# A change to a kernel

A Trainium2 kernel in raw Bass. Each change is traced through the code before it is run; then its result is given, and at the end why.

## The inputs

From the reference program:

~~~python
D_MODEL = 1024
BATCH = 1
SEQ = 512
DEPTH = 1
D_MIX = D_MODEL
RET_HEADS = 4
RET_WIDTH = D_MIX // 2
RET_HEAD_DIM = RET_WIDTH // RET_HEADS
RET_CHUNK = 128
ROPE_BASE = 10000.0
SGU_GROUPS = 4
SGU_WIDTH = D_MIX - RET_WIDTH
SGU_GROUP_DIM = SGU_WIDTH // SGU_GROUPS
SGU_CHUNK = 128
IN_COLS = 4 * RET_WIDTH + 2 * SGU_WIDTH
N_EXPERT_GROUPS = 4
EXPERTS_PER_GROUP = 8
TOP_K = 2
EXPERT_FF = D_MODEL // 4
ROUTER_BIAS_SCALE = 0.01
EPS = 1e-6
kernel_name = 'hybrid_retention_sgu_hmoe_block'
_drawn_inputs = setup_inputs
def setup_inputs(seed: int = 0) -> dict:
    key = jax.random.key(seed)
    ks = jax.random.split(key, 17)
    G, E, F = N_EXPERT_GROUPS, EXPERTS_PER_GROUP, EXPERT_FF
    nrm = jax.random.normal
    return {
        'x': nrm(ks[0], (BATCH, SEQ, D_MODEL), jnp.float32),
        'positions': jnp.broadcast_to(jnp.arange(SEQ, dtype=jnp.int32), (BATCH, SEQ)),
        'norm_mix_gain': 1.0 + 0.02 * nrm(ks[1], (DEPTH, D_MODEL), jnp.float32),
        'w_in': nrm(ks[2], (DEPTH, D_MODEL, IN_COLS), jnp.float32) * D_MODEL ** -0.5,
        'ret_gn_gain': 1.0 + 0.02 * nrm(ks[3], (DEPTH, RET_WIDTH), jnp.float32),
        'sgu_norm_gain': 1.0 + 0.02 * nrm(ks[4], (DEPTH, SGU_WIDTH), jnp.float32),
        'sgu_w': nrm(ks[5], (DEPTH, SGU_GROUPS, SGU_CHUNK, SGU_CHUNK), jnp.float32) * SGU_CHUNK ** -0.5,
        'sgu_b': 1.0 + 0.1 * nrm(ks[6], (DEPTH, SGU_GROUPS, SGU_CHUNK), jnp.float32),
        'w_out': nrm(ks[7], (DEPTH, D_MIX, D_MODEL), jnp.float32) * D_MIX ** -0.5,
        'norm_ffn_gain': 1.0 + 0.02 * nrm(ks[8], (DEPTH, D_MODEL), jnp.float32),
        'w_router_group': nrm(ks[9], (DEPTH, D_MODEL, G), jnp.float32) * D_MODEL ** -0.5,
        'b_router_group': ROUTER_BIAS_SCALE * nrm(ks[10], (DEPTH, G), jnp.float32),
        'w_router_expert': nrm(ks[11], (DEPTH, G, D_MODEL, E), jnp.float32) * D_MODEL ** -0.5,
        'b_router_expert': ROUTER_BIAS_SCALE * nrm(ks[12], (DEPTH, G, E), jnp.float32),
        'w_expert_gate_up': nrm(ks[13], (DEPTH, G, E, D_MODEL, F), jnp.float32) * D_MODEL ** -0.5,
        'w_expert_up': nrm(ks[14], (DEPTH, G, E, D_MODEL, F), jnp.float32) * D_MODEL ** -0.5,
        'w_expert_down': nrm(ks[15], (DEPTH, G, E, F, D_MODEL), jnp.float32) * F ** -0.5,
        'final_norm_gain': 1.0 + 0.02 * nrm(ks[16], (D_MODEL,), jnp.float32),
    }
def setup_inputs(seed=0):
    import zlib
    import numpy as np
    out = dict(_drawn_inputs(seed))
    spreads = {}
    factors = {'ret_gn_gain': 8.933,
     'sgu_norm_gain': 11.403,
     'b_router_group': 11.735,
     'b_router_expert': 18.801,
     'final_norm_gain': 8.176,
     'norm_ffn_gain': 2.748}
    for name, (base, spread) in spreads.items():
        noise = np.random.default_rng([zlib.crc32(name.encode()), seed]).standard_normal(out[name].shape)
        drawn = base * np.exp(spread * noise) if base else spread * noise
        out[name] = __import__('jax').numpy.asarray(drawn.astype(out[name].dtype))
    for name, factor in factors.items():
        out[name] = (out[name] * factor).astype(out[name].dtype)
    return out
~~~

## The kernel

This version passes the check below. Parts that the changes do not touch are left out, as marked.

~~~python
from contextlib import ExitStack
import numpy as np
import concourse.bass as bass
from concourse import mybir
P = 128
F32 = mybir.dt.float32
F32R = mybir.dt.float32r
F16 = mybir.dt.float16
I32 = mybir.dt.int32
U32 = mybir.dt.uint32
ALU = mybir.AluOpType
ACT = mybir.ActivationFunctionType
AX = mybir.AxisListType.X
D = 1024
S = 512
NT = S // P
ND = D // P
H = 4
DH = 128
HALF = DH // 2
R = H * DH
NB_IN = 6
NB = NB_IN + 2
G = 4
EPG = 8
NE = G * EPG
FF = 256
NF = FF // P
TOPK = 2
WIN = 64
RANKS = S
NWIN = RANKS // WIN
UNUSED = 2048
NPAIR = NE // 2
EPS = 1e-6
ROPE_BASE = 10000.0
NEG = -3.0e38
MAGIC = 1.5 * 2.0 ** 23
PI_BELOW = 3.1415925
TWO_PI = (6.28125, 4059 * 2.0 ** -21, 2 * np.pi - 6.28125 - 4059 * 2.0 ** -21)
RAW = 4
RING = 6
GP = RING // 2
NGROUP = NPAIR // GP
LAST = NPAIR - GP * (NGROUP - 1)
SMALL = 16 * 15
BLOCK_COL = [1, 0, 2, 5, 4, 3]
KB, QB, VB, VSB, UB, GB = range(6)
STEPS = [(b, k) for b in range(NB_IN) for k in range(ND)] + \
        [(NB_IN + c, k) for c in range(2) for k in (4, 5, 6, 7, 0, 1, 2, 3)]
NSTEP = len(STEPS)
C_ID, C_CAUSAL = 0, 128
C_QD, C_KD, C_CD, C_FREQ, C_I32, C_EPS = 256, 260, 264, 268, 332, 364
C_N = 368
H_BEFORE, H_ONES, H_PLACE, H_BASE, H_ROW = 0, 128, 256, 384, 416
H_N = H_ROW + TOPK * NT * 2
# ... lines 57 to 77 left out
class Banks:
    def __init__(self, banks, full, read):
        self.banks, self.full, self.read, self.order = banks, full, read, {}
    def add(self, item):
        self.order[item] = len(self.order)
    def turn(self, item):
        return self.order[item] % len(self.banks), self.order[item] // len(self.banks)
    def bank(self, item):
        return self.banks[self.turn(item)[0]]
    def filled(self, item):
        return self.full[self.turn(item)[0]]
    def done(self, item):
        return self.read[self.turn(item)[0]]
    def wait_free(self, eng, item):
        i, before = self.turn(item)
        if before:
            eng.wait_ge(self.read[i], before)
    def wait_full(self, eng, item):
        i, before = self.turn(item)
        eng.wait_ge(self.full[i], before + 1)
    def wait_read(self, eng, item):
        i, before = self.turn(item)
        eng.wait_ge(self.read[i], before + 1)
class Chain:
    def __init__(self, eng, sem):
        self.eng, self.sem, self.n = eng, sem, 0
    def __call__(self, ins):
        ins.then_inc(self.sem, 1)
        self.n += 1
    def settle(self):
        self.eng.wait_ge(self.sem, self.n)
INPUTS = ["x", "positions", "norm_mix_gain", "w_in", "ret_gn_gain", "sgu_norm_gain", "sgu_w", "sgu_b",
          "w_out", "norm_ffn_gain", "w_router_group", "b_router_group", "w_router_expert",
          "b_router_expert", "w_expert_gate_up", "w_expert_up", "w_expert_down", "final_norm_gain"]
def flat(ap):
    return ap.rearrange("p a b c -> p (a b c)")
def build(nc, A, out):
    ctx = ExitStack()
    with ctx:
        at = {"next": 0}
        base = (nc.sbuf_base + 63) // 64 * 64
        def place(name, shape, dt, offset):
            return nc.alloc_sbuf_tensor_at("sb_" + name, list(shape), dt, offset=base + offset)
        def sb(name, shape, dt=F32):
            size = int(np.prod(shape[1:])) * (2 if dt == F16 else 4)
            t = place(name, shape, dt, at["next"])
            at["next"] += (size + 31) // 32 * 32
            return t
        def psum(name):
            return ctx.enter_context(nc.psum_tensor("ps_" + name, [P, 512], F32))
        def sem(name):
            return ctx.enter_context(nc.semaphore(name))
        KiB = 1024
# ... lines 131 to 143 left out
        gnaggr = sb("gnaggr", [P, NT, H, 2])
        gnrs = sb("gnrs", [P, 2, NT, H])
        vss = sb("vss", [P, 3, NT, G])
        actT = sb("actT", [P, 2, NF, WIN])
        silu_g = sb("silu_g", [P, 2, NF, WIN])
        crowded = sb("crowded", [P, 1], I32)
        most = sb("most", [P, 1])
        gsub = sb("gsub", [P, NT, G])
# ... lines 152 to 167 left out
        pairs = sb("pairs", [P, NT, TOPK, NE], F16)
# ... lines 169 to 180 left out
        hx = place("hx", [P, NT, D], F32, arena + 4 * KiB)
        xsT = place("xsT", [P, ND, P], F32, arena + 4 * KiB)
        ysb = place("ysb", [P, D], F32, arena + 8 * KiB)
        at["next"] = arena + 24 * KiB
        ring = at["next"]
        slot_size = 24 * KiB
        wg = [place(f"wg{i}", [P, ND, FF], F32, ring + slot_size * i) for i in range(RING)]
        wu = [place(f"wu{i}", [P, ND, FF], F32, ring + slot_size * i + 8 * KiB) for i in range(RING)]
        wd = [place(f"wd{i}", [P, NF, D], F32, ring + slot_size * i + 16 * KiB) for i in range(RING)]
        rows = ring + slot_size
        krow = place("krow", [P, NT, H, DH], F32, rows)
        vrow = place("vrow", [P, NT, H, DH], F32, rows + 8 * KiB)
# ... lines 193 to 225 left out
        bk = [psum(f"bank{i}") for i in range(8)]
        hx_rows = nc.dram_tensor("hx_rows", [S, D], F32).ap()
        y_rows = nc.dram_tensor("y_rows", [TOPK * S, D], F32).ap()
# ... lines 229 to 270 left out
        s_xsT = sem("window_halves_ready")
        s_auxf = [sem(f"aux_bank_full{i}") for i in range(2)]
        s_auxr = [sem(f"aux_bank_read{i}") for i in range(2)]
        s_mainf = [sem(f"main_bank_full{i}") for i in range(6)]
        s_mainr = [sem(f"main_bank_read{i}") for i in range(6)]
        s_wgu = [sem(f"gate_up_weights_loaded{i}") for i in range(RING)]
        s_wd = [sem(f"down_weights_loaded{i}") for i in range(RING)]
        s_gu = sem("gate_up_done")
        s_silu = sem("silu_made")
        s_act = sem("activation_made")
        s_down = sem("down_done")
        s_yl = sem("expert_rows_left_half_made")
        s_yr = sem("expert_rows_right_half_made")
        s_yout = sem("expert_rows_stored")
        g_w = sem("general_weights_loaded")
# ... lines 286 to 291 left out
        g_xsT = sem("general_halves_ready")
        g_gu = sem("general_gate_up_done")
        g_silu = sem("general_silu_made")
        g_act = sem("general_activation_made")
        g_down = sem("general_down_done")
        g_yl = sem("general_rows_left_half_made")
        g_yr = sem("general_rows_right_half_made")
        g_yout = sem("general_rows_stored")
# ... lines 300 to 331 left out
        for _, item in beside:
            if item[0] not in ("logits", "ranks"):
                aux.add(item)
        def heads(bank):
            return bank[:, :].rearrange("p (h d) -> p h d", h=H)
        ident = const[:, C_ID:C_ID + P]
        causal = const[:, C_CAUSAL:C_CAUSAL + P]
        before = consth[:, H_BEFORE:H_BEFORE + P]
        ones = consth[:, H_ONES:H_ONES + P]
        def along(ap, n):
            return ap.unsqueeze(1).broadcast_to([P, n, ap.shape[1]])
        def spread(ap, n):
            return ap.unsqueeze(len(ap.shape)).broadcast_to([*ap.shape, n])
        w_gate = A["w_expert_gate_up"].rearrange("l g e (p k) f -> (l g e) p k f", p=P)
        w_up = A["w_expert_up"].rearrange("l g e (p k) f -> (l g e) p k f", p=P)
        w_down = A["w_expert_down"].rearrange("l g e (p j) n -> (l g e) p j n", p=P)
        def one(ap, e):
            return ap[bass.ds(e, 1)].squeeze(0) if not isinstance(e, int) else ap[e]
        block = ctx.enter_context(nc.Block())
        def at_least(eng, sem, i, mul, add):
            if isinstance(i, int):
                if mul * i + add > 0:
                    eng.wait_ge(sem, mul * i + add)
            else:
                eng.wait_ge(sem, i * mul + add)
        def group_loop(eng, group):
            group(0, GP)
            with eng.Fori(1, NGROUP - 1) as r:
                group(r, GP)
            group(NGROUP - 1, LAST)
        def comes(r, q):
            return not isinstance(r, int) or GP * r + q < NPAIR
        def if_crowded(eng):
            eng.wait_ge(s_crowd, 1)
            return eng.If(eng.value_load(crowded[0:1, 0:1], min_val=0, max_val=1) >= 1)
        def gate_up_bank(s):
            return bk[s % 2][:, 0:2 * NF * WIN].rearrange("p (c w) -> p c w", w=WIN)
        down_bank = [bk[2], bk[3]]
        ids_bank = bk[4]
        half_bank = [bk[6], bk[7]]
        def wait_step(eng, g):
            if g % ND == ND - 1:
                main.wait_full(eng, (STEPS[g][0], NT - 1))
            else:
                eng.wait_ge(s_step, g + 1 - g // ND)
        def tokens(t):
            return slice(t * P, (t + 1) * P)
        def half_rows(half):
            return slice(4 * half, 4 * half + 4)
        @block.sync
        def _(sp):
            for t in range(NT):
                sp.dma_start(x[:, t, :], A["x"][0, tokens(t), :]).then_inc(s_x[t], 16)
            def gate_up(slot, e, *sems):
                sp.dma_start(wg[slot][:], one(w_gate, e)).then_inc(sems[0], 16)
                sp.dma_start(wu[slot][:], one(w_up, e)).then_inc(sems[0], 16)
            def down(slot, e, sem):
                sp.dma_start(wd[slot][:], one(w_down, e)).then_inc(sem, 16)
            for g, (b, k) in enumerate(STEPS):
                if g >= RAW:
# ... lines 392 to 398 left out
                if g == 8:
                    gate_up(0, 0, s_wgu[0])
                    down(0, 0, s_wd[0])
                if g == 57:
                    aux.wait_read(sp, ("mT", NT - 2, 0))
                    aux.wait_read(sp, ("mT", NT - 1, 0))
                if g in (57, 60):
                    sp.dma_start(wg[1 + g // 60][:], one(w_gate, 1 + g // 60)
                                 ).then_inc(s_wgu[1 + g // 60], 16)
                if g in (58, 61):
                    sp.dma_start(wu[1 + g // 60][:], one(w_up, 1 + g // 60)
                                 ).then_inc(s_wgu[1 + g // 60], 16)
                if g == 59:
                    down(1, 1, s_wd[1])
            down(2, 2, s_wd[2])
            main.wait_full(sp, (NB - 1, NT - 1))
            gate_up(4, 4, s_wgu[4])
            for t in range(NT):
                sp.wait_ge(s_hx, t + 1)
                sp.dma_start(hx_rows[tokens(t), :], hx[:, t, :]).then_inc(s_hxout, 16)
            down(4, 4, s_wd[4])
            sp.wait_ge(s_xs, 16)
            main.wait_full(sp, ("logits",))
            for slot in (3, 5):
                gate_up(slot, slot, s_wgu[slot])
                down(slot, slot, s_wd[slot])
            def group(r, slots):
                for slot in range(slots):
                    e = r * RING + (slot + RING)
                    at_least(sp, s_gu, r, RING, slot + 1)
                    gate_up(slot, e, s_wgu[slot])
                    at_least(sp, s_down, r, RING, slot + 1)
                    down(slot, e, s_wd[slot])
            group(0, RING)
            with sp.Fori(1, NGROUP - 1) as r:
                group(r, RING)
            group(NGROUP - 1, 2 * LAST - RING)
            sp.wait_ge(s_down, NE)
            with if_crowded(sp):
                gate_up(0, 0, g_w)
                down(0, 0, g_w)
                with sp.Fori(1, NE) as e:
                    sp.wait_ge(g_down, e * NWIN)
                    gate_up(0, e, g_w)
                    down(0, e, g_w)
            sp.wait_ge(s_yout, 16 * NPAIR)
            with if_crowded(sp):
                sp.wait_ge(g_yout, 16 * NE * NWIN)
# ... lines 447 to 454 left out
        def _(act):
            small = [0]
            def load(dst, src, slow=False):
                act.dma_start(dst, src, allow_slow_non_contiguous=slow).then_inc(s_small, 16)
                small[0] += 16
# ... lines 460 to 476 left out
            def sum_squares(t, kind, scratch):
                if kind + t:
                    act.wait_ge(s_ss, NT * (kind // 2) + t)
                act.activation(scratch, x[:, t, :], ACT.Square,
                               accum_out=stat[:, 3 * kind, t:t + 1]).then_inc(s_ss, 1)
            def half_squares(t, half):
                if NT * half + t:
                    act.wait_ge(s_hss, NT * half + t)
                act.activation(wide[:], x[:, t, half * R:(half + 1) * R], ACT.Square,
                               accum_out=half_ss[:, half, t:t + 1]).then_inc(s_hss, 1)
            def deviation(kind, t, squares, bias):
                act.activation(stat[:, 3 * kind + 1, t], squares, ACT.Sqrt, scale=1.0 / D, bias=bias
                               ).then_inc(s_sd, 1)
            eps = const[:, C_EPS:C_EPS + 1]
            def w_high(g):
                b, k = STEPS[g]
                act.wait_ge(s_raw[g % RAW], 16 * (g // RAW + 1))
                if g >= RAW:
                    wait_step(act, g - RAW)
                    act.wait_ge(s_wlo, g - RAW + 1)
                act.activation(w_hi[:, g % RAW, :], w_raw[:, g % RAW, :], ACT.Copy,
                               scale=gmix[:, k:k + 1] if b < NB_IN else 1.0).then_inc(s_whi, 1)
            def read_aux(item, dst):
                aux.wait_full(act, item)
                act.activation(dst, heads(aux.bank(item)), ACT.Copy).then_inc(aux.done(item), 1)
            def transposed_high(name, dst, t, half):
                item = (name, t, half)
                aux.wait_full(act, item)
                act.activation(dst[:, half_rows(half), tokens(t)], heads(aux.bank(item)),
                               ACT.Copy).then_inc(s_thi, 1)
            def rows(b, dst, func):
                for t in range(NT):
                    main.wait_full(act, (b, t))
                    act.activation(dst[:, t, :], main.bank((b, t))[:, :], func
                                   ).then_inc(main.done((b, t)), 1)
# ... lines 512 to 576 left out
            act.activation(gexp[:], gsub[:], ACT.Exp).then_inc(s_exp, 1)
            act.wait_ge(s_arg, 2)
            act.activation(e2[:], esub[:], ACT.Exp).then_inc(s_exp, 1)
            def silu(r, s):
                at_least(act, s_gu, r, RING, s + 1)
                at_least(act, s_act, r, RING, s - 1)
                act.activation(silu_g[:, s % 2], gate_up_bank(s)[:, 0:NF, :], ACT.Silu
                               ).then_inc(s_silu, 1)
            def y_left(r, q):
                at_least(act, s_down, r, RING, 2 * q + 2)
                at_least(act, s_yout, r, 16 * GP, 16 * q)
                act.activation(ysb[:, 0:R], down_bank[0][:, :], ACT.Copy).then_inc(s_yl, 1)
            def group(r, pairs):
                for q in range(pairs):
                    silu(r, 2 * q + 1)
                    if comes(r, q + 1):
                        silu(r, 2 * q + 2)
                    y_left(r, q)
            silu(0, 0)
            group_loop(act, group)
            with if_crowded(act):
                act.wait_ge(s_yout, 16 * NPAIR)
                with act.Fori(0, NE * NWIN) as n:
                    act.wait_ge(g_gu, n + 1)
                    act.activation(silu_g[:, 0], gate_up_bank(0)[:, 0:NF, :], ACT.Silu
                                   ).then_inc(g_silu, 1)
                    act.wait_ge(g_down, n + 1)
                    act.activation(ysb[0:WIN, 0:R], down_bank[0][0:WIN, :], ACT.Copy
                                   ).then_inc(g_yl, 1)
                    act.wait_ge(g_yout, n * 16 + 16)
# ... lines 607 to 612 left out
        def _(pool):
# ... lines 614 to 637 left out
            def gather(dst, rows, sem):
                pool.indirect_dma_start(
                    out=dst, out_offset=None, in_=hx_rows[:, :],
                    in_offset=bass.IndirectOffsetOnAxis(ap=rows, axis=0),
                    bounds_check=S - 1, oob_is_err=False).then_inc(sem, 16)
            def scatter(src, rows, sem):
                pool.indirect_dma_start(
                    out=y_rows[:, :], out_offset=bass.IndirectOffsetOnAxis(ap=rows, axis=0),
                    in_=src, in_offset=None,
                    bounds_check=TOPK * S - 1, oob_is_err=False).then_inc(sem, 16)
            def gather_pair(r, q):
                at_least(pool, s_rowof, r, GP, q + 1)
                at_least(pool, s_tr, r, 2 * GP, 2 * q)
                pool.sem_inc(s_turn, 1)
                gather(xs[:], row_of[:, q % GP, 0:1], s_xs)
            def scatter_pair(r, q):
                at_least(pool, s_yl, r, GP, q + 1)
                at_least(pool, s_yr, r, GP, q + 1)
                pool.sem_inc(s_turn, 1)
                scatter(ysb[:], row_of[:, q % GP, 1:2], s_yout)
# ... lines 658 to 660 left out
            gather_pair(0, 1)
            def group(r, pairs):
                for q in range(pairs):
                    if comes(r, q + 2):
                        gather_pair(r, q + 2)
                    scatter_pair(r, q)
            group_loop(pool, group)
            with if_crowded(pool):
                pool.wait_ge(s_yout, 16 * NPAIR)
                with pool.Fori(0, NE * NWIN) as n:
                    pool.wait_ge(g_rowof, n + 1)
# ... lines 672 to 679 left out
        def _(dve):
            own = Chain(dve, c_dve)
            def rstd(kind, t, sds):
                dve.wait_ge(s_sd, sds)
                return dve.reciprocal(stat[:, 3 * kind + 2, t], stat[:, 3 * kind + 1, t])
            def rstd_of(kind, t):
                return stat[:, 3 * kind + 2, t:t + 1]
            def w_low(g):
                b, k = STEPS[g]
                dve.wait_ge(s_whi, g + 1)
                dst, raw, high = w_lo[:, g % RAW, :], w_raw[:, g % RAW, :], w_hi[:, g % RAW, :]
                if b < NB_IN:
                    ins = dve.scalar_tensor_tensor(dst, raw, gmix[:, k:k + 1], high.bitcast(F32),
                                                   ALU.mult, ALU.subtract)
                else:
                    ins = dve.tensor_tensor(dst, raw, high.bitcast(F32), ALU.subtract)
                ins.then_inc(s_wlo, 1)
            made = [0]
            def transposed_low(name, hi, lo, t, half):
                item = (name, t, half)
                made[0] += 1
                dve.wait_ge(s_thi, made[0])
                at = (slice(None), half_rows(half), tokens(t))
                dve.tensor_tensor(lo[at], heads(aux.bank(item)), hi[at].bitcast(F32), ALU.subtract
                                  ).then_inc(aux.done(item), 1)
            def normalise(t):
                dve.tensor_scalar(hrow[:, t % 2, :], x[:, t, :], rstd_of(0, t), None, ALU.mult
                                  ).then_inc(s_h, 1)
# ... lines 708 to 757 left out
            def mask(n):
                aux.wait_full(dve, ("scores", n))
                dve.tensor_tensor(scT[:, n % 2], heads(aux.bank(("scores", n))), along(causal, H),
                                  ALU.mult).then_inc(aux.done(("scores", n)), 1)
            def next_state(n):
                aux.wait_full(dve, ("kv", n))
                kv, decay = heads(aux.bank(("kv", n))), spread(const[:, C_CD:C_CD + H], DH)
                if n:
                    own(dve.tensor_tensor(kvt[:], kv, state[:, n % 2], ALU.add))
                    own.settle()
                    kv = kvt[:]
                dve.tensor_tensor(state[:, (n + 1) % 2], kv, decay, ALU.mult
                                  ).then_inc(aux.done(("kv", n)), 1)
            def variance(n):
                aux.wait_read(dve, ("o", n))
                for h in range(H):
                    own(dve.bn_stats(gnstat[:, n, h, :], orow[:, n, h, :]))
                own.settle()
                for h in range(H):
                    ins = dve.bn_aggr(gnaggr[:, n, h, :], gnstat[:, n, h, :])
                    if n == NT - 1 and h == H - 1:
                        ins.then_inc(s_gnv, 1)
            def gate_tokens(t):
                item = ("gating", t)
                aux.wait_full(dve, item)
                main.wait_read(dve, (UB, t))
                for g in range(G):
                    u = urow[:, t, g * P:(g + 1) * P]
                    ins = dve.scalar_tensor_tensor(u, aux.bank(item)[:, g * P:(g + 1) * P],
                                                   bsgu[:, g:g + 1], u, ALU.add, ALU.mult)
                ins.then_inc(aux.done(item), 1)
            def residual(c):
                for t in range(NT):
                    item = (NB_IN + c, t)
                    main.wait_full(dve, item)
                    part = x[:, t, c * R:(c + 1) * R]
                    dve.tensor_tensor(part, main.bank(item)[:, :], part, ALU.add
                                      ).then_inc(main.done(item), 1)
# ... lines 796 to 853 left out
            residual(1)
            rstd(1, slice(0, NT), 1 + NT).then_inc(s_rstd, 1)
            dve.wait_ge(s_rstd, 1)
            main.wait_full(dve, ("logits",))
# ... lines 858 to 903 left out
            def one_hots(width, src, sem):
                for t in range(NT):
                    for pick in range(TOPK):
                        ins = dve.tensor_scalar(onehot[:, pick, t, 0:width],
                                                consth[:, H_PLACE:H_PLACE + width],
                                                src[:, t, pick:pick + 1], None, ALU.is_equal)
                ins.then_inc(sem, 1)
            def hot(r, q):
                first = isinstance(r, int) and GP * r + q == 0
                at_least(dve, s_moved, r, GP, q)
                at_least(dve, s_ids, r, GP, q)
                src = place_of if first else place_on
                one_hots(P, src, s_hot)
                at_least(dve, s_hot, r, GP, q + 1)
                dve.tensor_scalar(place_on[:], src[:], -2.0 * RANKS, None, ALU.add
                                  ).then_inc(s_moved, 1)
            def row_numbers(r, q):
                at_least(dve, s_ids, r, GP, q + 1)
                at_least(dve, s_yout, r, 16 * GP, 16 * (q - GP + 1))
                dve.tensor_scalar(row_of[:, q % GP, :], ids_bank[:, 0:2], float(UNUSED), None, ALU.add
                                  ).then_inc(s_rowof, 1)
# ... lines 925 to 929 left out
            own.settle()
            dve.tensor_scalar(crowded[:], most[:], float(WIN), None, ALU.is_gt).then_inc(s_crowd, 1)
            dve.wait_ge(s_exp, 2)
            own(dve.tensor_reduce(gden[:], gexp[:], AX, ALU.add))
# ... lines 934 to 940 left out
            def gained(half, width, sem):
                ps = half_bank[half][:, 0:4 * P].rearrange("p (k w) -> p k w", k=4)[:, :, 0:width]
                dve.tensor_tensor(xsT[:, half_rows(half), 0:width], ps,
                                  spread(gffn_s[:, half_rows(half)], width), ALU.mult).then_inc(sem, 1)
            def gained_pair(r, q):
                at_least(dve, s_gu, r, RING, 2 * q)
                for half in range(2):
                    at_least(dve, s_tr, r, 2 * GP, 2 * q + half + 1)
                    gained(half, P, s_xsT)
            def multiply(r, s):
                at_least(dve, s_silu, r, RING, s + 1)
                at_least(dve, s_down, r, RING, s - 1)
                dve.tensor_tensor(actT[:, s % 2], silu_g[:, s % 2], gate_up_bank(s)[:, NF:2 * NF, :],
                                  ALU.mult).then_inc(s_act, 1)
            def y_right(r, q):
                at_least(dve, s_down, r, RING, 2 * q + 2)
                at_least(dve, s_yout, r, 16 * GP, 16 * q)
                dve.tensor_copy(ysb[:, R:D], down_bank[1][:, :]).then_inc(s_yr, 1)
            def group(r, pairs):
                for q in range(pairs):
                    multiply(r, 2 * q + 1)
                    if comes(r, q + 1):
                        gained_pair(r, q + 1)
                    if comes(r, q + 2):
                        hot(r, q + 2)
                        row_numbers(r, q + 2)
                    if comes(r, q + 1):
                        multiply(r, 2 * q + 2)
                    y_right(r, q)
            gained_pair(0, 0)
            multiply(0, 0)
            group_loop(dve, group)
            with if_crowded(dve):
                dve.wait_ge(s_yout, 16 * NPAIR)
                dve.tensor_copy(place_on[:], place_of[:]).then_inc(g_moved, 1)
                with dve.Fori(0, NE * NWIN) as n:
# ... lines 977 to 984 left out
                    for half in range(2):
                        dve.wait_ge(g_tr, n * 2 + (half + 1))
                        gained(half, WIN, g_xsT)
                    dve.wait_ge(g_silu, n + 1)
                    dve.tensor_tensor(actT[:, 0], silu_g[:, 0], gate_up_bank(0)[:, NF:2 * NF, :],
                                      ALU.mult).then_inc(g_act, 1)
                    dve.wait_ge(g_down, n + 1)
                    dve.tensor_copy(ysb[0:WIN, R:D], down_bank[1][0:WIN, :]).then_inc(g_yr, 1)
                    dve.wait_ge(g_yout, n * 16 + 16)
            dve.wait_ge(s_gain, 16)
            def finish(t):
                own(rstd(2, slice(t, t + 1), 2 + NT + t))
                own.settle()
                dve.scalar_tensor_tensor(outrow[:, t, :], x[:, t, :], rstd_of(2, t), gain_row[:],
                                         ALU.mult, ALU.mult).then_inc(s_out, 1)
# ... lines 1000 to 1010 left out
        def _(pe):
            def transposes(item, chunks, last=None):
                for i, chunk in enumerate(chunks):
                    ins = pe.transpose(aux.bank(item)[:, i * P:(i + 1) * P], chunk, ident)
                ins.then_inc(aux.filled(item), 1)
            def every_kth(row, half):
                cols = row[:].rearrange("p (q k) -> p k q", k=ND)
                return [cols[:, 4 * half + i, :] for i in range(4)]
            def head_products(item, left, right):
                for h in range(H):
                    ins = pe.matmul(aux.bank(item)[:, h * P:(h + 1) * P], left(h), right(h),
                                    start=True, stop=True)
                ins.then_inc(aux.filled(item), 1)
# ... lines 1024 to 1108 left out
            def step(g):
# ... lines 1110 to 1113 left out
                for t in range(NT):
                    if g == NB_IN * ND or g == NB_IN * ND + 4:
                        aux.wait_read(pe, ("mT", t, int(g == NB_IN * ND)))
                    if first:
                        main.wait_free(pe, (b, t))
# ... lines 1119 to 1138 left out
            def row_sums(width, sem):
                for pick in range(TOPK):
                    for t in range(NT):
                        c = H_ROW + 2 * (NT * pick + t)
                        ins = pe.matmul(ids_bank[0:width, 0:2], onehot[:, pick, t, 0:width],
                                        consth[:, c:c + 2], start=(pick + t == 0),
                                        stop=(pick == TOPK - 1 and t == NT - 1))
                ins.then_inc(sem, 1)
            def window_halves(sem):
                for half in range(2):
                    for i, cols in enumerate(every_kth(xs, half)):
                        ins = pe.transpose(half_bank[half][:, i * P:(i + 1) * P], cols, ident)
                    ins.then_inc(sem, 1)
            def gate_up(slot, first, bank):
                for w, c in ((wg[slot], 0), (wu[slot], NF)):
                    for f in range(NF):
                        for k in range(ND):
                            ins = pe.matmul(bank[:, c + f, :], w[:, k, f:FF:NF],
                                            xsT[:, k, first:first + WIN],
                                            start=(k == 0), stop=(k == ND - 1))
                return ins
            def down(slot, acts, first):
                for c in range(2):
                    for f in range(NF):
                        ins = pe.matmul(down_bank[c][first:first + WIN, :], acts[:, f, :],
                                        wd[slot][:, f, c * R:(c + 1) * R],
                                        start=(f == 0), stop=(f == NF - 1))
                return ins
            def pair_rows(r, q):
                at_least(pe, s_hot, r, GP, q + 1)
                at_least(pe, s_rowof, r, GP, q)
                row_sums(P, s_ids)
            def pair_halves(r, q):
                at_least(pe, s_xs, r, 16 * GP, 16 * (q + 1))
                at_least(pe, s_xsT, r, 2 * GP, 2 * q)
                window_halves(s_tr)
            def expert_gate_up(r, s):
                slot = s % RING
                if s % 2 == 0:
                    at_least(pe, s_xsT, r, 2 * GP, s + 2)
                at_least(pe, s_wgu[slot], r, 32, 32 * (s // RING + 1))
                at_least(pe, s_act, r, RING, s - 1)
                gate_up(slot, s % 2 * WIN, gate_up_bank(s)).then_inc(s_gu, 1)
            def expert_down(r, s):
                slot = s % RING
                at_least(pe, s_wd[slot], r, 16, 16 * (s // RING + 1))
                at_least(pe, s_act, r, RING, s + 1)
                if s % 2 == 0:
                    at_least(pe, s_yl, r, GP, s // 2)
                    at_least(pe, s_yr, r, GP, s // 2)
                down(slot, actT[:, s % 2], s % 2 * WIN).then_inc(s_down, 1)
            def group(r, pairs):
                for q in range(pairs):
                    expert_gate_up(r, 2 * q + 1)
                    if comes(r, q + 1):
                        pair_halves(r, q + 1)
                    expert_down(r, 2 * q)
                    if comes(r, q + 2):
                        pair_rows(r, q + 2)
                    if comes(r, q + 1):
                        expert_gate_up(r, 2 * q + 2)
                    expert_down(r, 2 * q + 1)
            pair_rows(0, 0)
            pair_rows(0, 1)
            pair_halves(0, 0)
            pe.wait_ge(s_crowd, 1)
            expert_gate_up(0, 0)
            group_loop(pe, group)
            with if_crowded(pe):
                pe.wait_ge(s_yl, NPAIR)
                pe.wait_ge(s_yr, NPAIR)
                with pe.Fori(0, NE) as e:
                    with pe.Fori(0, NWIN) as w:
# ... lines 1212 to 1215 left out
                        window_halves(g_tr)
                        pe.wait_ge(g_xsT, n * 2 + 2)
                        pe.wait_ge(g_w, e * 48 + 48)
                        gate_up(0, 0, gate_up_bank(0)).then_inc(g_gu, 1)
                        pe.wait_ge(g_act, n + 1)
                        down(0, actT[:, 0], 0).then_inc(g_down, 1)
                        pe.wait_ge(g_yl, n + 1)
                        pe.wait_ge(g_yr, n + 1)
def kernel(**inputs):
    from concourse import bacc
    from concourse.bass_utils import run_bass_kernel_spmd
    nc = bacc.Bacc("TRN2", target_bir_lowering=False, num_devices=1)
    wide, half = constants()
    arrays = {"in_" + n: np.ascontiguousarray(inputs[n]) for n in INPUTS}
    arrays["in_constants"], arrays["in_constants_half"] = wide, half
    A = {n[3:]: nc.dram_tensor(n, a.shape, mybir.dt.from_np(a.dtype), kind="ExternalInput").ap()
         for n, a in arrays.items()}
    out = nc.dram_tensor("out", (1, S, D), F32, kind="ExternalOutput").ap()
    build(nc, A, out)
    r = run_bass_kernel_spmd(nc, [arrays], core_ids=[0])
    return r.results[0]["out"]
~~~

## The check

Each version is built for the chip and then run in the instruction-level simulator with its race detector on. The run must end, and the outputs must be finite and agree with the reference within bounds. A version can fail by a data race, a semaphore race, a deadlock, NaN or inf, wrong values, a read of memory that it has not written, or a refusal by the build. The simulator fills memory that was never written with NaN and refuses most reads of bytes that still belong to an earlier tile.

## Change 1, to the kernel above

~~~diff
--- before.py
+++ after.py
@@ -144,8 +144,9 @@
         gnaggr = sb("gnaggr", [P, NT, H, 2])
         gnrs = sb("gnrs", [P, 2, NT, H])
         vss = sb("vss", [P, 3, NT, G])
-        actT = sb("actT", [P, 2, NF, WIN])
-        silu_g = sb("silu_g", [P, 2, NF, WIN])
+        actT = sb("actT", [P, NF, P])
+        silu_g = sb("silu_g", [P, FF])
+        acts = sb("acts", [P, FF])
         crowded = sb("crowded", [P, 1], I32)
         most = sb("most", [P, 1])
         gsub = sb("gsub", [P, NT, G])
@@ -184,8 +185,7 @@
         at["next"] = arena + 24 * KiB
         ring = at["next"]
         slot_size = 24 * KiB
-        wg = [place(f"wg{i}", [P, ND, FF], F32, ring + slot_size * i) for i in range(RING)]
-        wu = [place(f"wu{i}", [P, ND, FF], F32, ring + slot_size * i + 8 * KiB) for i in range(RING)]
+        wgu = [place(f"wgu{i}", [P, ND, 2, FF], F32, ring + slot_size * i) for i in range(RING)]
         wd = [place(f"wd{i}", [P, NF, D], F32, ring + slot_size * i + 16 * KiB) for i in range(RING)]
         rows = ring + slot_size
         krow = place("krow", [P, NT, H, DH], F32, rows)
@@ -273,11 +273,13 @@
         s_auxr = [sem(f"aux_bank_read{i}") for i in range(2)]
         s_mainf = [sem(f"main_bank_full{i}") for i in range(6)]
         s_mainr = [sem(f"main_bank_read{i}") for i in range(6)]
-        s_wgu = [sem(f"gate_up_weights_loaded{i}") for i in range(RING)]
-        s_wd = [sem(f"down_weights_loaded{i}") for i in range(RING)]
+        s_wgu = [sem(f"gate_up_weights_loaded{q}") for q in range(GP)]
+        s_wd = [sem(f"down_weights_loaded{q}") for q in range(GP)]
         s_gu = sem("gate_up_done")
         s_silu = sem("silu_made")
         s_act = sem("activation_made")
+        s_at = sem("activation_transposed")
+        s_actT = sem("transposed_activation_ready")
         s_down = sem("down_done")
         s_yl = sem("expert_rows_left_half_made")
         s_yr = sem("expert_rows_right_half_made")
@@ -293,6 +295,8 @@
         g_gu = sem("general_gate_up_done")
         g_silu = sem("general_silu_made")
         g_act = sem("general_activation_made")
+        g_at = sem("general_activation_transposed")
+        g_actT = sem("general_transposed_activation_ready")
         g_down = sem("general_down_done")
         g_yl = sem("general_rows_left_half_made")
         g_yr = sem("general_rows_right_half_made")
@@ -364,8 +368,7 @@
         def if_crowded(eng):
             eng.wait_ge(s_crowd, 1)
             return eng.If(eng.value_load(crowded[0:1, 0:1], min_val=0, max_val=1) >= 1)
-        def gate_up_bank(s):
-            return bk[s % 2][:, 0:2 * NF * WIN].rearrange("p (c w) -> p c w", w=WIN)
+        gate_up_bank, act_bank = bk[0], bk[1]
         down_bank = [bk[2], bk[3]]
         ids_bank = bk[4]
         half_bank = [bk[6], bk[7]]
@@ -382,9 +385,13 @@
         def _(sp):
             for t in range(NT):
                 sp.dma_start(x[:, t, :], A["x"][0, tokens(t), :]).then_inc(s_x[t], 16)
-            def gate_up(slot, e, *sems):
-                sp.dma_start(wg[slot][:], one(w_gate, e)).then_inc(sems[0], 16)
-                sp.dma_start(wu[slot][:], one(w_up, e)).then_inc(sems[0], 16)
+            def gate(slot, e, sem):
+                sp.dma_start(wgu[slot][:, :, 0, :], one(w_gate, e)).then_inc(sem, 16)
+            def up(slot, e, sem):
+                sp.dma_start(wgu[slot][:, :, 1, :], one(w_up, e)).then_inc(sem, 16)
+            def gate_up(slot, e, sem):
+                gate(slot, e, sem)
+                up(slot, e, sem)
             def down(slot, e, sem):
                 sp.dma_start(wd[slot][:], one(w_down, e)).then_inc(sem, 16)
             for g, (b, k) in enumerate(STEPS):
@@ -402,38 +409,41 @@
                 if g == 57:
                     aux.wait_read(sp, ("mT", NT - 2, 0))
                     aux.wait_read(sp, ("mT", NT - 1, 0))
-                if g in (57, 60):
-                    sp.dma_start(wg[1 + g // 60][:], one(w_gate, 1 + g // 60)
-                                 ).then_inc(s_wgu[1 + g // 60], 16)
-                if g in (58, 61):
-                    sp.dma_start(wu[1 + g // 60][:], one(w_up, 1 + g // 60)
-                                 ).then_inc(s_wgu[1 + g // 60], 16)
+                    gate(1, 1, s_wgu[0])
+                if g == 58:
+                    up(1, 1, s_wgu[0])
                 if g == 59:
-                    down(1, 1, s_wd[1])
-            down(2, 2, s_wd[2])
+                    down(1, 1, s_wd[0])
+                if g == 60:
+                    gate(2, 2, s_wgu[1])
+                if g == 61:
+                    up(2, 2, s_wgu[1])
+            down(2, 2, s_wd[1])
             main.wait_full(sp, (NB - 1, NT - 1))
-            gate_up(4, 4, s_wgu[4])
+            gate_up(4, 4, s_wgu[2])
             for t in range(NT):
                 sp.wait_ge(s_hx, t + 1)
                 sp.dma_start(hx_rows[tokens(t), :], hx[:, t, :]).then_inc(s_hxout, 16)
-            down(4, 4, s_wd[4])
+            down(4, 4, s_wd[2])
             sp.wait_ge(s_xs, 16)
             main.wait_full(sp, ("logits",))
             for slot in (3, 5):
-                gate_up(slot, slot, s_wgu[slot])
-                down(slot, slot, s_wd[slot])
-            def group(r, slots):
-                for slot in range(slots):
-                    e = r * RING + (slot + RING)
-                    at_least(sp, s_gu, r, RING, slot + 1)
-                    gate_up(slot, e, s_wgu[slot])
-                    at_least(sp, s_down, r, RING, slot + 1)
-                    down(slot, e, s_wd[slot])
-            group(0, RING)
+                gate_up(slot, slot, s_wgu[slot // 2])
+                down(slot, slot, s_wd[slot // 2])
+            def group(r, pairs):
+                for q in range(pairs):
+                    e = r * RING + (2 * q + RING)
+                    at_least(sp, s_gu, r, GP, q + 1)
+                    for i in range(2):
+                        gate_up(2 * q + i, e + i, s_wgu[q])
+                    at_least(sp, s_down, r, GP, q + 1)
+                    for i in range(2):
+                        down(2 * q + i, e + i, s_wd[q])
+            group(0, GP)
             with sp.Fori(1, NGROUP - 1) as r:
-                group(r, RING)
-            group(NGROUP - 1, 2 * LAST - RING)
-            sp.wait_ge(s_down, NE)
+                group(r, GP)
+            group(NGROUP - 1, LAST - GP)
+            sp.wait_ge(s_down, NPAIR)
             with if_crowded(sp):
                 gate_up(0, 0, g_w)
                 down(0, 0, g_w)
@@ -577,28 +587,23 @@
             act.activation(gexp[:], gsub[:], ACT.Exp).then_inc(s_exp, 1)
             act.wait_ge(s_arg, 2)
             act.activation(e2[:], esub[:], ACT.Exp).then_inc(s_exp, 1)
-            def silu(r, s):
-                at_least(act, s_gu, r, RING, s + 1)
-                at_least(act, s_act, r, RING, s - 1)
-                act.activation(silu_g[:, s % 2], gate_up_bank(s)[:, 0:NF, :], ACT.Silu
-                               ).then_inc(s_silu, 1)
+            def silu(r, q):
+                at_least(act, s_gu, r, GP, q + 1)
+                act.activation(silu_g[:], gate_up_bank[:, 0:FF], ACT.Silu).then_inc(s_silu, 1)
             def y_left(r, q):
-                at_least(act, s_down, r, RING, 2 * q + 2)
+                at_least(act, s_down, r, GP, q + 1)
                 at_least(act, s_yout, r, 16 * GP, 16 * q)
                 act.activation(ysb[:, 0:R], down_bank[0][:, :], ACT.Copy).then_inc(s_yl, 1)
             def group(r, pairs):
                 for q in range(pairs):
-                    silu(r, 2 * q + 1)
-                    if comes(r, q + 1):
-                        silu(r, 2 * q + 2)
+                    silu(r, q)
                     y_left(r, q)
-            silu(0, 0)
             group_loop(act, group)
             with if_crowded(act):
                 act.wait_ge(s_yout, 16 * NPAIR)
                 with act.Fori(0, NE * NWIN) as n:
                     act.wait_ge(g_gu, n + 1)
-                    act.activation(silu_g[:, 0], gate_up_bank(0)[:, 0:NF, :], ACT.Silu
+                    act.activation(silu_g[0:WIN, :], gate_up_bank[0:WIN, 0:FF], ACT.Silu
                                    ).then_inc(g_silu, 1)
                     act.wait_ge(g_down, n + 1)
                     act.activation(ysb[0:WIN, 0:R], down_bank[0][0:WIN, :], ACT.Copy
@@ -943,32 +948,34 @@
                 dve.tensor_tensor(xsT[:, half_rows(half), 0:width], ps,
                                   spread(gffn_s[:, half_rows(half)], width), ALU.mult).then_inc(sem, 1)
             def gained_pair(r, q):
-                at_least(dve, s_gu, r, RING, 2 * q)
+                at_least(dve, s_gu, r, GP, q)
                 for half in range(2):
                     at_least(dve, s_tr, r, 2 * GP, 2 * q + half + 1)
                     gained(half, P, s_xsT)
-            def multiply(r, s):
-                at_least(dve, s_silu, r, RING, s + 1)
-                at_least(dve, s_down, r, RING, s - 1)
-                dve.tensor_tensor(actT[:, s % 2], silu_g[:, s % 2], gate_up_bank(s)[:, NF:2 * NF, :],
-                                  ALU.mult).then_inc(s_act, 1)
+            def multiply(r, q):
+                at_least(dve, s_silu, r, GP, q + 1)
+                dve.tensor_tensor(acts[:], silu_g[:], gate_up_bank[:, FF:2 * FF], ALU.mult
+                                  ).then_inc(s_act, 1)
+            def transposed_acts(r, q):
+                at_least(dve, s_at, r, GP, q + 1)
+                dve.tensor_copy(actT[:], act_bank[:, 0:NF * P].rearrange("p (j w) -> p j w", j=NF)
+                                ).then_inc(s_actT, 1)
             def y_right(r, q):
-                at_least(dve, s_down, r, RING, 2 * q + 2)
+                at_least(dve, s_down, r, GP, q + 1)
                 at_least(dve, s_yout, r, 16 * GP, 16 * q)
                 dve.tensor_copy(ysb[:, R:D], down_bank[1][:, :]).then_inc(s_yr, 1)
             def group(r, pairs):
                 for q in range(pairs):
-                    multiply(r, 2 * q + 1)
+                    if comes(r, q + 2):
+                        hot(r, q + 2)
+                    multiply(r, q)
+                    if comes(r, q + 2):
+                        row_numbers(r, q + 2)
+                    transposed_acts(r, q)
                     if comes(r, q + 1):
                         gained_pair(r, q + 1)
-                    if comes(r, q + 2):
-                        hot(r, q + 2)
-                        row_numbers(r, q + 2)
-                    if comes(r, q + 1):
-                        multiply(r, 2 * q + 2)
                     y_right(r, q)
             gained_pair(0, 0)
-            multiply(0, 0)
             group_loop(dve, group)
             with if_crowded(dve):
                 dve.wait_ge(s_yout, 16 * NPAIR)
@@ -986,8 +993,11 @@
                         dve.wait_ge(g_tr, n * 2 + (half + 1))
                         gained(half, WIN, g_xsT)
                     dve.wait_ge(g_silu, n + 1)
-                    dve.tensor_tensor(actT[:, 0], silu_g[:, 0], gate_up_bank(0)[:, NF:2 * NF, :],
+                    dve.tensor_tensor(acts[0:WIN, :], silu_g[0:WIN, :], gate_up_bank[0:WIN, FF:2 * FF],
                                       ALU.mult).then_inc(g_act, 1)
+                    dve.wait_ge(g_at, n + 1)
+                    dve.tensor_copy(actT[:], act_bank[:, 0:NF * P].rearrange("p (j w) -> p j w", j=NF)
+                                    ).then_inc(g_actT, 1)
                     dve.wait_ge(g_down, n + 1)
                     dve.tensor_copy(ysb[0:WIN, R:D], down_bank[1][0:WIN, :]).then_inc(g_yr, 1)
                     dve.wait_ge(g_yout, n * 16 + 16)
@@ -1149,20 +1159,27 @@
                     for i, cols in enumerate(every_kth(xs, half)):
                         ins = pe.transpose(half_bank[half][:, i * P:(i + 1) * P], cols, ident)
                     ins.then_inc(sem, 1)
-            def gate_up(slot, first, bank):
-                for w, c in ((wg[slot], 0), (wu[slot], NF)):
-                    for f in range(NF):
-                        for k in range(ND):
-                            ins = pe.matmul(bank[:, c + f, :], w[:, k, f:FF:NF],
-                                            xsT[:, k, first:first + WIN],
-                                            start=(k == 0), stop=(k == ND - 1))
+            def gate_up(slots):
+                for k in range(ND):
+                    for i, slot in enumerate(slots):
+                        half = slice(i * WIN, (i + 1) * WIN)
+                        ins = pe.matmul(gate_up_bank[half, :], xsT[:, k, half],
+                                        wgu[slot][:, k].rearrange("p w f -> p (w f)"),
+                                        start=(k == 0), stop=(k == ND - 1))
                 return ins
-            def down(slot, acts, first):
+            def transposed_acts(sem):
+                cols = acts[:].rearrange("p (q j) -> p j q", j=NF)
+                for j in range(NF):
+                    ins = pe.transpose(act_bank[:, j * P:(j + 1) * P], cols[:, j, :], ident)
+                ins.then_inc(sem, 1)
+            def down(slots):
                 for c in range(2):
                     for f in range(NF):
-                        ins = pe.matmul(down_bank[c][first:first + WIN, :], acts[:, f, :],
-                                        wd[slot][:, f, c * R:(c + 1) * R],
-                                        start=(f == 0), stop=(f == NF - 1))
+                        for i, slot in enumerate(slots):
+                            half = slice(i * WIN, (i + 1) * WIN)
+                            ins = pe.matmul(down_bank[c][half, :], actT[:, f, half],
+                                            wd[slot][:, f, c * R:(c + 1) * R],
+                                            start=(f == 0), stop=(f == NF - 1))
                 return ins
             def pair_rows(r, q):
                 at_least(pe, s_hot, r, GP, q + 1)
@@ -1172,37 +1189,31 @@
                 at_least(pe, s_xs, r, 16 * GP, 16 * (q + 1))
                 at_least(pe, s_xsT, r, 2 * GP, 2 * q)
                 window_halves(s_tr)
-            def expert_gate_up(r, s):
-                slot = s % RING
-                if s % 2 == 0:
-                    at_least(pe, s_xsT, r, 2 * GP, s + 2)
-                at_least(pe, s_wgu[slot], r, 32, 32 * (s // RING + 1))
-                at_least(pe, s_act, r, RING, s - 1)
-                gate_up(slot, s % 2 * WIN, gate_up_bank(s)).then_inc(s_gu, 1)
-            def expert_down(r, s):
-                slot = s % RING
-                at_least(pe, s_wd[slot], r, 16, 16 * (s // RING + 1))
-                at_least(pe, s_act, r, RING, s + 1)
-                if s % 2 == 0:
-                    at_least(pe, s_yl, r, GP, s // 2)
-                    at_least(pe, s_yr, r, GP, s // 2)
-                down(slot, actT[:, s % 2], s % 2 * WIN).then_inc(s_down, 1)
+            def pair_gate_up(r, q):
+                at_least(pe, s_xsT, r, 2 * GP, 2 * q + 2)
+                at_least(pe, s_act, r, GP, q)
+                at_least(pe, s_wgu[q % GP], r, 64, 64 * (q // GP + 1))
+                gate_up((2 * q % RING, 2 * q % RING + 1)).then_inc(s_gu, 1)
+            def pair_down(r, q):
+                at_least(pe, s_act, r, GP, q + 1)
+                transposed_acts(s_at)
+                at_least(pe, s_wd[q % GP], r, 32, 32 * (q // GP + 1))
+                at_least(pe, s_actT, r, GP, q + 1)
+                at_least(pe, s_yl, r, GP, q)
+                at_least(pe, s_yr, r, GP, q)
+                down((2 * q % RING, 2 * q % RING + 1)).then_inc(s_down, 1)
             def group(r, pairs):
                 for q in range(pairs):
-                    expert_gate_up(r, 2 * q + 1)
+                    pair_gate_up(r, q)
                     if comes(r, q + 1):
                         pair_halves(r, q + 1)
-                    expert_down(r, 2 * q)
                     if comes(r, q + 2):
                         pair_rows(r, q + 2)
-                    if comes(r, q + 1):
-                        expert_gate_up(r, 2 * q + 2)
-                    expert_down(r, 2 * q + 1)
+                    pair_down(r, q)
             pair_rows(0, 0)
             pair_rows(0, 1)
             pair_halves(0, 0)
             pe.wait_ge(s_crowd, 1)
-            expert_gate_up(0, 0)
             group_loop(pe, group)
             with if_crowded(pe):
                 pe.wait_ge(s_yl, NPAIR)
@@ -1216,9 +1227,11 @@
                         window_halves(g_tr)
                         pe.wait_ge(g_xsT, n * 2 + 2)
                         pe.wait_ge(g_w, e * 48 + 48)
-                        gate_up(0, 0, gate_up_bank(0)).then_inc(g_gu, 1)
+                        gate_up((0,)).then_inc(g_gu, 1)
                         pe.wait_ge(g_act, n + 1)
-                        down(0, actT[:, 0], 0).then_inc(g_down, 1)
+                        transposed_acts(g_at)
+                        pe.wait_ge(g_actT, n + 1)
+                        down((0,)).then_inc(g_down, 1)
                         pe.wait_ge(g_yl, n + 1)
                         pe.wait_ge(g_yr, n + 1)
 def kernel(**inputs):
~~~

### Trace

1. The hunks in order.
   - Buffers: `actT` becomes `[P, NF, P]`, `silu_g` becomes `[P, FF]`, and `acts [P, FF]` is new.
   - Ring: `wg`/`wu` merge into `wgu [P, ND, 2, FF]`.
   - Semaphores: `s_wgu` and `s_wd` shrink from six to three. `s_at`, `s_actT`, `g_at`, `g_actT` are new.
   - Banks: gate/up uses `bk[0]` only, and `act_bank` is `bk[1]`.
   - SP: loads go by pair, and the early loads of slots 1 and 2 are rewritten.
   - ACT: one `silu` per pair. DVE: one `multiply` per pair, a new copy `transposed_acts`, and `hot` moved ahead of `multiply`.
   - PE: gate/up has tokens on output partitions, then transposes, then an interleaved `down`. The crowded branch follows suit.

2. Sizes. `wgu` takes 8*2*256*4 = 16 KiB, ending where `wd` starts at +16 KiB. `actT` stays 1 KiB, `silu_g` stays 1 KiB, and `acts` adds 1 KiB. The total depends on left-out allocations and cannot be formed. Semaphores: minus six plus four. PSUM is unchanged.

3. Gate/up arithmetic. `gate_up_bank[half, :]` is 64 partitions by 512 fp32, exactly 2 KiB. lhsT is `xsT[:, k, half]`, `[128, 64]`; the moving operand is `wgu[slot][:, k]` flattened to `[128, 512]`. Row p, k of the weights is model index 8p+k, and `every_kth` puts column 8p+k at partition p, chunk k. These match. Columns 0:256 are gate and 256:512 are up, as `silu` and `multiply` read them. Rows 0-63 belong to the even expert and 64-127 to the odd, as before.

4. Do two accumulation groups open in one bank spoil each other? For k=0 both slots issue `start=True`, then k=1..7 alternate. The Trainium skill's PSUM page says the bits are cleared per bank and per 32-partition quadrant written. Slot 0 writes quadrants 0-1 and slot 1 writes quadrants 2-3, so neither start clears the other's bits. `down` interleaves in the same way, f=0 starting each half separately. Both sums stay whole.

5. Transpose arithmetic. `acts` viewed as "p (q j) -> p j q" gives column 2q+j for chunk j. Its transpose puts hidden unit 2q+j at partition q, and `w_down` "(p j) n" puts row 2p+j at partition p, chunk j. `actT[:, f, half]` meets `wd[slot][:, f, ...]` correctly. The output of each transpose is 128 fp32 columns, two of them in 1 KiB of `bk[1]`. The copy reads PSUM on DVE into SBUF, which is legal.

6. Weight semaphores. Initial `s_wgu[0]`: slot 0 gives 32 at g=8, gate 1 and up 1 give 32, total 64. `s_wgu[1]`: slot 2 at g=60 and 61, slot 3 later, 64. `s_wgu[2]`: slots 4 and 5, 64. `s_wd[0..2]` get 32 each.
   Trips: r=0, q=0 waits 64; r=2, q=1 waits 192. With NPAIR=16, GP=3, NGROUP=5, LAST=4, the last trip r=4, q=3 uses slots 0 and 1 and waits 256+128 = 384, six rounds.
   SP reloads: r=3, q=2 gives experts 28 and 29; r=4, q=0 gives 30 and 31. Six rounds land on `s_wgu[0]`.

7. Can several DMAs sharing a semaphore satisfy a wait early? Every PE wait takes the full 64 or 32 of a round. The next round is issued only after `s_gu` or `s_down` of that pair, which follows PE's wait. Partial completions cannot be borrowed. The reload waits for the last matmul, and PE completes matmuls in order, so both slots have been read.

8. The early loads. `gate(1)` at g=57 now touches alternate 1 KiB runs across ring+24..40 KiB, so it reaches `vrow`, where formerly only `krow` was overwritten; `up` came at g=58. Is `vrow` still live? Just before it come `aux.wait_read` on `("mT", 2, 0)` and `("mT", 3, 0)`. The mixed output is transposed only after retention has consumed values. The former `up` load had no extra wait of its own at g=58, only the per-step raw-ring handling, whose lines are partly left out. For slot 2, `gate(2)` at g=60 now reaches the +8..16 KiB part one step sooner than `up`. The layout there is left out, but one step inside the second output block releases no earlier mixing row, and the mixed transposes are read by every such step up to 63. No overlap can be shown from printed lines.
   Gate and up rows alternate in disjoint 1 KiB runs, so those two DMAs do not overwrite each other.

9. Reuse of the single buffers.
   - `bk[0]`: gate/up of q waits `s_act >= q`; `multiply` of q-1 came after `silu` of q-1. ACT and DVE never read it together, since `multiply` waits `s_silu >= q+1`.
   - `silu_g`: `silu(q)` waits `s_gu >= q+1`, behind PE's `s_act >= q`.
   - `acts`: DVE's copy of q-1 waited `s_at >= q` before `multiply(q)` is issued.
   - `bk[1]`: PE waited `s_actT >= q` before `down` of q-1, ahead of the transposes of q.
   - `actT`: `y_right(q-1)` waited `s_down >= q` before DVE's copy of q.
   - `xsT`: `gained_pair(q+1)` waits `s_gu >= q+1`; `pair_gate_up(q)` waits `s_xsT >= 2q+2`.
   - Down banks wait `s_yl`, `s_yr >= q`.

10. Deadlock, trip q=0. DVE: `hot(2)` needs `s_ids >= 2`, supplied before the loop. PE: gate/up 0, halves 1 (gather 1 is already issued), rows 2 need `s_hot >= 3` from `hot(2)` and `s_rowof >= 2`. DVE `multiply(0)` needs only silu 0. `row_numbers(2)` needs `s_ids >= 3`, which PE gives before `pair_down(0)`. PE then transposes, DVE copies, PE runs down, and `y_right(0)` follows.
    Middle, pair 7: `row_numbers(9)` needs `s_yout >= 112`, scatters 0..6; scatter 6 needs `y_right(6)`, which was issued before it. Gather 8, ahead of scatter 6 on Pool, needs `s_rowof >= 9` and `s_tr >= 16`, both from the previous trip.
    Last, pair 15: `comes` drops halves and rows, and `s_down` reaches 16, matching `sp.wait_ge(s_down, NPAIR)`. The circle stays open.

11. Moving `hot` earlier: does it overwrite `onehot` while PE reads it? `hot(q+2)` waits `s_ids >= q+2`, the completion of rows q+1. `place_on` is rewritten only after `s_hot >= q+3`. `row_of` slot (q+2)%3 is covered by `s_yout >= 16q`, its previous scatter q-1.

12. Crowded branch. `multiply` fills `acts[0:WIN]` while the transpose reads all 128 rows; rows 64-127 hold pair 15's finite values, written in the main loop. Only `actT[:, f, 0:64]` is used. DVE waits `g_at`, PE waits `g_actT`, and the previous `g_down` precedes the copy. Expert reload waits `g_down` at e*NWIN, and 48 per expert still holds.

13. Weighing. The riskiest new accesses are `gate(1)` and `gate(2)` over both halves of their slots; the two `mT` waits close the first on the printed lines, though the map of slot 2 and the total space are unseen. In the pair loop, the new copy into `actT` is closed by `at_least(dve, s_down, r, GP, q + 1)` in the preceding `y_right`. No fault is found, so a pass is expected; the residual risk is a race on left-out row buffers or a space refusal.

Verdict before the run: it passes the check (chance of passing: 84 in 100).

### Result

The version passed the check.

## Why change 1 passed

A near version deadlocked:

~~~text
DeadlockException: Deadlock detected!
simulate(): machine quiescent with 8 timeline(s) still parked — deadlock:
  Core 0: DVE waits for PE, PE waits for DVE.
  The program has branches, so an instruction said to be still to come may never run.
  Core 0: DVE is stuck at I-1817 (TensorCopy, kernel.py:961): activation_transposed (Sem174) is 0 and must be >= 1. PE I-3493 (Matmult, kernel.py:1172) would add 1, but comes 10 instructions after I-3482, where PE is stuck; 9 more instructions would add to it.
[cut]
~~~

From that version to this one:

~~~diff
--- before.py
+++ after.py
@@ -967,11 +967,12 @@
             def group(r, pairs):
                 for q in range(pairs):
+                    if comes(r, q + 2):
+                        hot(r, q + 2)
                     multiply(r, q)
+                    if comes(r, q + 2):
+                        row_numbers(r, q + 2)
                     transposed_acts(r, q)
                     if comes(r, q + 1):
                         gained_pair(r, q + 1)
-                    if comes(r, q + 2):
-                        hot(r, q + 2)
-                        row_numbers(r, q + 2)
                     y_right(r, q)
             gained_pair(0, 0)
~~~

The change adds an activation transpose on PE, which the old layout did not need, so DVE now blocks mid-trip on PE's `s_at`. The weak place is the order of `hot` against that block. PE issues `pair_rows(r, q + 2)` before `pair_down(r, q)`, and `pair_rows` waits for `s_hot`: 3 on trip 0. Only `pair_down` runs `transposed_acts(s_at)`. In the passing version DVE calls `hot(r, q + 2)` ahead of `multiply(r, q)` and `transposed_acts(r, q)`. On trip 0 it needs only `s_moved` and `s_ids` at 2, so PE is released before DVE blocks.

The near version calls `hot` after `transposed_acts`. The message shows DVE at the TensorCopy with `activation_transposed` 0, needing 1, while PE stands at I-3482, 10 instructions ahead of the Matmult that would raise it. The message does not name PE's wait; it is likely `s_hot >= 3` in `pair_rows(0, 2)`, whose producer sits behind DVE's copy. The "9 more instructions" fit the ten printed transpose sites: 3 in the first group, 3 in the loop body, 4 in the last.

The rule comes from the code: each engine meets its own waits in order. Moving `row_numbers` ahead as well is safe, since its `s_ids` comes from `pair_rows`, issued before `pair_down`. Whether that second move was needed is not run.

On a chip. No chip run of this version is shown, and a pass in the simulator leaves that open.

The trace in hindsight. The forecast was right. Step 10 decided it: it put `hot(2)` first, found `s_ids >= 2` met before the loop, and followed `pair_rows`, the transposes and the copy round without a circle. The recounts hold: 384 for the last wait on `s_wgu[0]`, 112 for `row_numbers(9)`, 48 per expert. Step 8 rested on left-out lines and partly on a guess about what lies under slot 2; step 2 could not form the space total. The pass settles the build's space for the simulator check and shows no detected race in the early loads. It does not show that the crowded branch was executed.

To carry over. When a stage is handed to another engine and back inside a software-pipelined loop, list what that engine waits for before it reaches the handed stage, and check that the blocked engine issues those producers ahead of its own wait on the first trip.
